# A change to a kernel

A Trainium2 kernel in raw Bass. Each change is traced through the code before it is run; then its result is given, and at the end why.

## The inputs

From the reference program:

~~~python
D_MODEL = 2048
BATCH = 1
SEQ = 256
DEPTH = 1
MOBA_HEADS = 8
MOBA_HEAD_DIM = 128
MOBA_WIDTH = MOBA_HEADS * MOBA_HEAD_DIM
MOBA_BLOCK = 256
MOBA_TOPK = 3
MOBA_Q_CHUNK = 64
PARTIAL_ROPE_DIM = MOBA_HEAD_DIM // 4
MLA_HEADS = 8
MLA_NOPE_DIM = 128
MLA_ROPE_DIM = 64
MLA_V_DIM = 128
MLA_Q_RANK = 512
MLA_KV_RANK = 256
MLA_WIDTH = MLA_HEADS * MLA_V_DIM
MLA_Q_BLOCK = 128
ROPE_THETA = 500000.0
D_FF = -(-8 * D_MODEL // (3 * 256)) * 256
EPS = 1e-6
N_BRANCHES = 2
IN_SIZES = (MOBA_WIDTH, MOBA_WIDTH, MOBA_WIDTH, MLA_Q_RANK, MLA_KV_RANK, MLA_ROPE_DIM, N_BRANCHES * D_MODEL)
IN_COLS = sum(IN_SIZES)
N_MIXERS = 4
HEAD_DIM = 64
N_HEADS = D_MODEL // HEAD_DIM
N_KV_HEADS = N_HEADS // 4
GQA_GROUP = N_HEADS // N_KV_HEADS
WINDOW = 128
Q_BLOCK = 128
DIFF_HEADS = D_MODEL // (2 * HEAD_DIM)
DIFF_V_DIM = 2 * HEAD_DIM
HGRN_HEAD_DIM = 128
HGRN_HEADS = D_MODEL // HGRN_HEAD_DIM
HGRN_CHUNK = 64
IDX_HEADS = 16
IDX_DIM = 64
TOPK_MAX = 256
D_FF_2 = 5632
CONV_WIDTH = 3
def setup_inputs(seed=0):
    out = dict(first_inputs(seed))
    for name, value in second_inputs(seed + 1).items():
        if name != "x":
            out[name + "_2"] = value
    return out
def setup_inputs(seed=0):
    import zlib
    import numpy as np
    out = dict(_drawn_inputs(seed))
    spreads = {}
    factors = {'attn_norm': 4.994, 'q_norm': 8.0, 'kv_norm': 7.242, 'swa_sinks_2': 3.174, 'ffn_norm': 8.0}
    for name, (base, spread) in spreads.items():
        noise = np.random.default_rng([zlib.crc32(name.encode()), seed]).standard_normal(out[name].shape)
        drawn = base * np.exp(spread * noise) if base else spread * noise
        out[name] = __import__('jax').numpy.asarray(drawn.astype(out[name].dtype))
    for name, factor in factors.items():
        out[name] = (out[name] * factor).astype(out[name].dtype)
    return out
~~~

## The kernel

This version passes the check below. Parts that the changes do not touch are left out, as marked.

~~~python
import math
from contextlib import ExitStack
import numpy as np
import concourse.bass as bass
from concourse import mybir
F32 = mybir.dt.float32
F32R = mybir.dt.float32r
BF16 = mybir.dt.bfloat16
I32 = mybir.dt.int32
ALU = mybir.AluOpType
ACT = mybir.ActivationFunctionType
AX = mybir.AxisListType.X
P = 128
D = 2048
S = 256
KT = D // P
FF = 5632
NF = FF // 512
FT = FF // P
EPS = 1e-6
NEG = -1.0e30
RAW = 4
RING = 3
MAGIC = 12582912.0
TWO_PI = 2 * math.pi
SUMS = (0, 1, 2)
PLAIN = (3, 4, 5, 6, 7)
NS = len(SUMS)
DU = ((4, 8, 12), (4, 8, 12, 16, 5, 9))
NU = len(DU[0]) + len(DU[1])
EXP = (4, 8, 12, 16, 5, 9)
VU = ((0, 1, 2, 3, 4, 5), (1, 2, 3, 4, 5, 6, 7))
VW = ((3, 3, 3, 3, 3, 3), (3, 3, 3, 3, 3, 4, 3))
VFIRST = (10, 3)
VCLOSE = ((20, 20), (21, 18))
VROWS = (0, 1, 2, 3, 4, 5, 6, 7)
VROW = (0, 1, 2, 3, 4, 5, 1, 2, 3, 4, 5, 6, 7)
VTILES = 5
FINE = (16, 17)
LAST = 4
QKV, G1, UQ, UKV, G2, BR, OUT, FFN = 16, 64, 96, 104, 108, 140, 172, 204
DN, IN2, PART, POST, REST, FF2, DN2, END = 380, 468, 516, 524, 540, 548, 724, 812
SQ = (8, 10, 12, 20, 28, 36, 44, 52, 60)
SQ_WIDTH = (D, 512, 256, D, D, D, D, D, D)
def weight_chunks():
    rows = []
    def product(stage, weight, cols, kt, k_from=0, groups=None):
        for g in groups or range(len(cols)):
            c, n = cols[g]
            for k in range(k_from, kt, 2):
                rows.append((stage, g, k, min(2, kt - k), n, weight, c))
# ... lines 52 to 90 left out
def network_chunks(chunks):
    return {(row[0], row[1], row[2] // 2): t for t, row in enumerate(chunks) if row[0] in ("gate", "up")}
# ... lines 93 to 131 left out
def down_chunks(chunks, stage="dn"):
    return {(row[1], row[2] // 2): t for t, row in enumerate(chunks) if row[0] == stage}
def unit_table():
    return [(st, 2 * h, p) for st, pairs in (("dn", DU), ("dn2", VU)) for h in range(2) for p in pairs[h]]
def down_units(chunks):
    at = {st: down_chunks(chunks, st) for st in ("dn", "dn2")}
    return {at[st][i + z, p]: (n, z) for n, (st, i, p) in enumerate(unit_table()) for z in range(2)}
def last_stands(chunks):
    at = down_chunks(chunks, "dn2")
    return [at[i, p] for kind, i, p in last_steps() if kind in "wc"]
def down_stands(chunks):
    at = down_chunks(chunks)
    return [at[i, p] for kind, i, p in down_steps() if kind in "wc"]
# ... lines 145 to 187 left out
def ring_slots(work):
    slot, before, used = [], [], {}
    for u, (_, t) in enumerate(work):
        z = min(range(RING + 1 if FFN <= t < IN2 or t >= DN2 else RING), key=lambda x: used.get(x, x - 100))
        slot.append(z)
        before.append(used.get(z))
        used[z] = u
    return slot, before
def raw_slots(chunks):
    slot, before, load, used, loads = [0] * END, [None] * END, [0] * END, {}, {}
# ... lines 198 to 202 left out
        elif t in units:
# ... lines 204 to 207 left out
        before[t] = used[z][1] if z in used else None
# ... lines 209 to 212 left out
EMPTIED_BY = {"c": "AA", "qkv": "AA", "g": "AV", "uq": "AV", "ukv": "AV", "a": "VV", "b": "VV", "out": "VV",
# ... lines 214 to 216 left out
    first, last, order = {}, {}, []
# ... lines 218 to 222 left out
        last[g] = t
    banks, before, rank, users = {}, {}, {}, {}
# ... lines 225 to 231 left out
        banks[g] = (2 * g[1], 2 * g[1] + 1) if g[0] == "dn2" else ((0, 1) if n % 2 == 0 else (2, 3))
        before[g] = users.get(banks[g])
        users[banks[g]] = g
    for g in sorted(before, key=lambda z: last[z]):
        for half in (1, 0) if g[0] == "up" else (0, 1):
# ... lines 237 to 240 left out
def side_steps(chunks):
    at = [[] for _ in range(END + 1)]
    def put(t, *step):
        at[t].append(step)
# ... lines 245 to 361 left out
    put(546, "three", 6)
    for name, i in (("busy", 0), ("rs", 6), ("update", 0), ("Ttr", 16), ("Tsp", 16), ("update", 4)):
        put(547, name, i)
    for t, name, i in ((548, "Ttr", 17), (548, "Tsp", 17), (548, "update", 1), (548, "sq6", 0),
                       (549, "gain", 3), (549, "Ttr", 18), (549, "Ttr", 19), (549, "Tsp", 18), (549, "Tsp", 19),
                       (549, "update", 2), (550, "sq6", 1), (550, "Ttr", 20), (550, "Ttr", 21), (551, "Tsp", 20),
                       (551, "Tsp", 21), (551, "gain", 4), (551, "update", 3), (551, "sq6", 2), (552, "sq6", 3), (552, "Ttr", 22), (552, "Ttr", 23),
                       (552, "rs", 7), (552, "Tsp", 22), (552, "Tsp", 23), (552, "zero", 0),
                       (553, "line", 0), (554, "line", 1)):
        put(t, name, i)
    for g in range(2 * NF):
        for f in range(4):
            for j in range(3 if g % 2 == 0 else 5):
# ... lines 375 to 397 left out
def form_order(chunks):
    rows, stand = {}, 0
    for kind, i, p in down_steps():
        if i < 2:
            rows.setdefault(p, stand)
        stand += kind in "wc"
    return sorted(rows.items(), key=lambda z: z[1])
SIDE_BANKS = {"bias": 1, "ctr": 1, "krtr": 1, "qktr": 1, "score": 1, "ptr": 1, "pv": 1, "uqtr": 1, "mktr": 1, "mtr": 1,
              "Ttr": 1, "htr": 1, "ktr": 1, "qtr": 1, "pscore": 2, "pptr": 2, "ppv": 1, "busy": 1}
def side_banks(steps, down):
    bank, before, last, n, free2 = {}, {}, {}, 0, []
# ... lines 409 to 428 left out
def pieces(v, n):
    out = []
    for _ in range(n):
        e = math.floor(math.log2(abs(v)))
        q = 2.0 ** (e - 11)
        p = math.floor(v / q) * q
        out.append(p)
        v -= p
    return out
class Seat:
    def __init__(self, eng):
        self.eng, self.seen = eng, {}
    def wait_ge(self, sem, value):
        assert value > 0
        if value > self.seen.get(sem.name, 0):
            self.seen[sem.name] = value
            self.eng.wait_ge(sem, value)
def build(nc, A):
    ctx = ExitStack()
    with ctx:
        def sb(name, shape, dt=F32):
            return ctx.enter_context(nc.sbuf_tensor(name, shape, dt))
        def region(name, floats):
            sb(name, [P, floats])
            return nc.sbuf_base - 4 * floats
        def at(name, reg, off, shape, dt=F32):
            return nc.alloc_sbuf_tensor_at(name, [P] + shape, dt, offset=reg + 4 * off)
        def sems(names):
            return [ctx.enter_context(nc.semaphore("s_" + n)) for n in names.split()]
# ... lines 458 to 460 left out
        WX = sb("WX", [P, 2, 1024], F32R)
        EXH0 = sb("EXH0", [P, 4, P], F32R)
        EXL0 = sb("EXL0", [P, 4, P], F32R)
        X = sb("X", [P, 2, D])
# ... lines 465 to 471 left out
        TT = at("TT", rT, 0, [KT, 2, S], F32R)
        Th, Tl = TT[:, :, 0, :], TT[:, :, 1, :]
        G = at("G", rH, 0, [4, 2, 2, 512])
        MT = at("MT", rH, 0, [4, 2, 4, S], F32R)
        XG = at("XG", rH, 8176, [16 + KT * S])
        GX, XT = XG[:, 0:16], XG[:, 16:].rearrange("p (k s) -> p k s", k=KT)
        YF = at("YF", rH, 8192, [16, S])
        CTh = at("CTh", rH, 12288, [6, S], F32R)
        CTl = at("CTl", rH, 13824, [6, S], F32R)
        QT = at("QT", rH, 15360, [8, S])
        KTt = at("KTt", rH, 17408, [8, S])
        V = at("V", rH, 19456, [2, 1024])
        QR = at("QR", rH, 21504, [4, S])
        KR = at("KR", rW, 2304, [2, S])
        S1 = at("S1", rW, 0, [4, 384])
        PT1 = at("PT1", rW, 1536, [2, 384])
        HF = at("HF", rH, 0, [FT, S])
        PB = at("PB", rH, 11264, [NS, 7, 512])
# ... lines 490 to 493 left out
        XS = at("XS", rW, 0, [2, 2, 512])
        HI = at("HI", rH, 11264, [FT, S], F32R)
        HL = at("HL", rH, 0, [FT, S], F32R)
        RX = at("RX", rT, 4096, [4, 1024])
        TD = at("TD", rW, 0, [2, 512])
        XD = [at("XD0", rT, 0, [4, P]), at("XD1", rW, 1024, [4, P])]
        XR = at("XR", rW, 1536, [2, S])
        EXD = [None, at("EXD1", rW, 2048, [2, 4, P], F32R), at("EXD2", rN, 0, [2, 4, P], F32R),
               at("EXD3", rN, 1024, [2, 4, P], F32R)]
        SD = at("SD", rR, 0, [3, 512])
        ST = at("ST", rN, 0, [3, 512])
        Hh = at("Hh", rH, 0, [FT, S], F32R)
        Hl = at("Hl", rH, 11264, [FT, S], F32R)
        SG = at("SG", rW, 0, [2, 512])
        HID = at("HID", rW, 1024, [2, 2, 512])
        U = at("U", rW, 0, [4, 258])
        SG2 = at("SG2", rW, 1032, [4, S])
        C = at("C", rW, 2056, [3, S])
        KH = at("KH", rH, 0, [8, S], F32R)
        KL = at("KL", rH, 2048, [8, S], F32R)
        MG = at("MG", rH, 0, [2, D])
        VV = at("VV", rH, 4096, [2, 8, 2, 64], F32R)
        QP = at("QP", rH, 6144, [4, 2, S], F32R)
        YH = at("YH", rH, 8192, [16, S], F32R)
        YL = at("YL", rH, 12288, [16, S], F32R)
        BT = at("BT", rH, 16384, [2, 8, S])
        S2a = at("S2a", rH, 20480, [2, 768])
        S2b = at("S2b", rW, 0, [2, 768])
        PH = at("PH", rW, 1536, [2, 768], F32R)
        PL = [at("PL0", rR, 0, [768], F32R), at("PL1", rC, 0, [768], F32R)]
        YS = at("YS", rH, 22016, [2, S])
        PR = at("PR", rT, 6144, [2, 2, 512])
        MG2 = at("MG2", rT, 0, [2, D])
        VX = at("VX", rT, 1024, [2, S])
        VS = at("VS", rT, 1536, [4, P])
        VD = at("VD", rT, 3072, [2, 512])
        VE = at("VE", rW, 0, [3, 2, 4, P], F32R)
        LG = at("LG", rT, 4096, [2, 512])
        DG = at("DG", rC, 0, [2, P])
        NAT = at("NAT", rN, 0, [2, 1024])
        GB = at("GB", rN, 0, [D])
        ident = sb("ident", [P, P])
        mask = at("mask", rC, 0, [384])
        freq = sb("freq", [P, 48])
        CS = at("CS", rC, 384, [2, 96])
        SN = at("SN", rC, 576, [2, 96])
        GT = sb("GT", [P, 118])
        GFN = sb("GFN", [P, 16])
        CW = sb("CW", [P, 3, 88])
        SK = sb("SK", [P, 32])
        SS = sb("SS", [P, 9, 8])
        MEAN = sb("MEAN", [P, 9, 2])
        RS = sb("RS", [P, 10, 2])
        MHALF = sb("MHALF", [P, 2])
        PF = sb("PF", [P, 2])
        AS = sb("AS", [P, 6, 16])
        JK = sb("JK", [P, 512], BF16)
        RA = at("RA", rR, 0, [2, P])
        RB = at("RB", rR, 256, [2, P])
        RP = at("RP", rR, 512, [2, P])
        PI = sb("PI", [P, 2], I32)
# ... lines 555 to 558 left out
        RI = RP[:, :, :].rearrange("p t s -> p (t s)")
        R = RI.rearrange("p (s t) -> p t s", t=2)
        rs_x, rs_q, rs_kv, rs_2, rs_3, rs_4, rs_5, rs_6, rs_7, rs_34 = (RS[:, i, :] for i in range(10))
        bank = [ctx.enter_context(nc.psum_tensor(f"bank{i}", [P, 512], F32)) for i in range(8)]
        lines = nc.dram_tensor("bias_lines", [32, 384], F32)
        scales = nc.dram_tensor("scale_line", [P, 2], F32)
        l_raw = sems("raw0 raw1 raw2 raw3")
        s_cast, s_lo, s_mm, s_half, s_emptyA, s_emptyV = sems("cast lo mm half emptyA emptyV")
# ... lines 567 to 572 left out
        l_cw, l_lines, l_gf, l_g1, l_g3, l_bt0, l_bt1, l_out = sems("cw lines gf g1 g3 bt0 bt1 out")
        s_sq, s_red, s_mean, s_rs, s_rs34, s_mhalf = sems("sq red mean rs rs34 mhalf")
# ... lines 575 to 583 left out
        s_wsum, s_fold = sems("wsum fold")
# ... lines 585 to 593 left out
        s_mg, s_upd, s_busy, l_line, l_R, l_first = sems("mg upd busy line R first")
# ... lines 595 to 601 left out
        upto = [0] + [step_of["w", t] + 1 if ("w", t) in step_of else None for t in range(END)]
# ... lines 603 to 608 left out
        def slot_freed(t):
            if ("w", t) in step_of:
                return s_lo, step_of["w", t] + 1
            if t in units:
                return s_lo, step_of["hf"[units[t][1]], t] + 1
            if chunks[t][0] == "up":
                return s_lo, step_of["F", t] + 1
            return s_tc, chunks[t][1] + 1
        def raw_at(t):
            z = rslot[t]
            if z < RAW:
                return raw[:, z, :]
            if t in units:
                return RX[:, z - RAW, :]
            c, up = divmod(z - RAW, 2)
            return PB[:, c, 3 + 2 * up:5 + 2 * up, :].rearrange("p k n -> p (k n)")
        def two(z):
            return z.rearrange("p (b n) -> p b n", b=2)
        def pair_of(t):
            return SUMS.index(chunks[t][2] // 2)
        def ex_of(c):
            return ((EXH0, EXL0), (EXH1, EXL1), (EXH2, EXL2))[c]
        def exd_of(n):
            return (EXH0, EXL0) if n % 4 == 0 else tuple(EXD[n % 4][:, z, :, :] for z in range(2))
        def ex_at(n):
            return EXP.index(DU[n // 3 > 0][n if n < 3 else n - 3])
        def unit_steps(n):
            st, i, p = table[n]
            return {kind: step_of[kind, down_at[st][i + (kind == "f"), p]] for kind in "cfbh"}
        def rows_free(r):
            return s_mm, unit_steps(NU + max(m for m, x in enumerate(VROW) if x == r))["h"] + 1
        def rows_of(r):
            if r % VTILES < 2:
                return tuple(z[:, :, :] for z in ((EXH0, EXL0), (EXH2, EXL2))[r % VTILES])
            return tuple(VE[:, r % VTILES - 2, z, :, :] for z in range(2))
        XS0, XSUM0, EX0, SNAP0, FOLD0, MG0 = 2 * NS + 2, 4 * NS + 24, NS + 6, 2 * NF + 2, 16, 4
        def merged(t, i):
            return MG2[:, t, 512 * i:512 * (i + 1)]
        def hi_at(u):
            return whi[:, slot[u], :] if slot[u] < RING else WX[:, 0, :]
        def lo_at(u):
            return wlo[:, slot[u], :] if slot[u] < RING else WX[:, 1, :]
        def whole(u):
            kind, t = work[u]
            if kind == "b":
                return (TD if t < DN2 else VD)[:, units[t][0] % 2, :]
            if kind == "H":
                return PB[:, pair_of(t), 0:2, :].rearrange("p k n -> p (k n)")
            if kind == "B":
                c = pair_of(t)
                return PB[:, c:c + 2, 2, :] if c + 1 < NS else PB[:, c, 2, :]
            return raw_at(t)[:, 0:chunks[t][3] * chunks[t][4]]
        def parted(z, src):
            return two(z) if len(src.shape) == 3 else z[:, 0:src.shape[-1]]
        def ahead(u, c):
            return c < len(work) and c <= u + RING and (slot_before[c] is None or slot_before[c] < u)
        first, last, order, banks, bank_before, emptied = groups_of(chunks)
# ... lines 666 to 693 left out
        def halves(z):
            return z.rearrange("p (t n) -> p t n", t=2)
        def emptied_at(g, half):
            by, value = emptied[g + (half,)]
            return (s_emptyA if by == "A" else s_emptyV), value
# ... lines 699 to 743 left out
        def bt_view(c, e, n):
            base = BT[:, c % 2, 2 * e:2 * e + 2, 0:n]
            pat = [list(z) for z in base.ap]
            pat[-1] = [-1, n]
            return bass.AP(base.tensor, base.offset + n - 1, pat)
        def nat_of(i):
            return NAT[:, i % 2, :]
        def ukv_nat(i):
            return halves(NAT[:, i // 2, 512 * (i % 2):512 * (i % 2) + 512])
        def turned(i, z):
            return i + 1 if i < FINE[0] else FINE[0] + 2 * (i - FINE[0]) + z + 1 if i in FINE else i + 1 + len(FINE)
        def y_parts(h):
            return (CTh[:, h, :], CTl[:, h, :]) if h < 6 else (Th[:, h, :], Tl[:, h, :])
        def sync_program(eng):
            sp = Seat(eng)
            def fetch(t):
                _, _, k0, a, n, name, c = chunks[t]
                if t in units and raw_before[t] < DN:
                    sp.wait_ge(s_mm, upto[DN])
                elif t in units and t >= DN2 and raw_before[t] < DN2:
                    sp.wait_ge(s_mm, upto[DN2])
                elif raw_before[t] is not None:
                    sp.wait_ge(*slot_freed(raw_before[t]))
                out = raw_at(t)[:, 0:a * n].rearrange("p (a n) -> p a n", a=a)
                eng.dma_start(out, w[name][:, k0:k0 + a, c:c + n]).then_inc(l_raw[rslot[t]], 16)
            def fetch_xt(j):
                c = slice(16 + 2 * j * S if j else 0, 16 + 2 * (j + 1) * S)
                eng.dma_start(XG[:, c], A["x_t"][:, c]).then_inc(l_xt[j], 16)
            x_v = A["x"].rearrange("b (t p) d -> p (b t) d", p=P)
            def fetch_x(c):
                eng.dma_start(X[:, :, 512 * c:512 * c + 512], x_v[:, :, 512 * c:512 * c + 512]).then_inc(l_x[c], 16)
# ... lines 775 to 803 left out
        def gpsimd_program(eng):
            po = Seat(eng)
            def row_rstd(r):
                if r:
                    po.wait_ge(s_rs, r)
                po.wait_ge(s_mean, r + 1)
                eng.tensor_tensor(RS[:, r, :], MEAN[:, r, :], MHALF[:, :], ALU.pow).then_inc(s_rs, 1)
            def load_bias(c):
                src = bass.AP(lines, 8 * c * 384, [[1, P], [384, 8], [1, S]])
                eng.dma_start(BT[:, c % 2, :, :], src).then_inc((l_bt0, l_bt1)[c % 2], 16)
            def heads_low(pairs):
                for i in pairs:
                    po.wait_ge(s_yhi2, i + 1)
                    eng.tensor_tensor(YL[:, i, :], YS[:, i % 2, :], YH[:, i, :].bitcast(F32),
                                      ALU.subtract).then_inc(s_Y2, 1)
# ... lines 819 to 822 left out
            eng.dma_start(PI[:, :], A["positions"].rearrange("b (t p) -> p (b t)", p=P),
                          allow_slow_non_contiguous=True).then_inc(l_pos, 16)
            po.wait_ge(l_raw[rslot[1]], 16)
            eng.dma_start(tb, A["rel_bias_table_2"]).then_inc(l_tb, 16)
            eng.dma_start(oh, A["c_bias"][:, 0:384]).then_inc(l_oh, 16)
            eng.dma_start(ng, A["c_bias"][:, 384:768]).then_inc(l_ng, 16)
            eng.dma_start(GT[:, :], A["gains_t"][:, 0:118]).then_inc(l_gains, 16)
            eng.dma_start(ident[:, :], A["c_main"][:, 0:128]).then_inc(l_ident, 16)
            po.wait_ge(s_mhalf, 2)
            eng.memset(KR[64:128, 0, :], 0.0).then_inc(s_kz, 1)
            po.wait_ge(s_kz, 1)
            eng.memset(KR[0:64, 1, :], 0.0).then_inc(s_kz, 1)
            po.wait_ge(s_kz, 2)
            po.wait_ge(s_biasln, 1)
            eng.dma_start(lines[:, :], oh).then_inc(l_lines, 16)
            row_rstd(0)
# ... lines 839 to 843 left out
            row_rstd(3)
            po.wait_ge(s_uqtr, 8)
            po.wait_ge(s_mktr, 4)
            po.wait_ge(s_mm, unit_steps(6)["h"] + 1)
            for z in range(2):
                po.wait_ge(*emptied_at(("up", NF - 1), z))
            eng.dma_start(GB[:, :], bass.AP(A["final_norm"].tensor, 0, [[0, P], [1, D]])).then_inc(l_gf, 16)
            row_rstd(4)
            po.wait_ge(s_mm, upto[IN2])
            po.wait_ge(l_lines, 16)
            po.wait_ge(s_rs, 5)
            load_bias(0)
            load_bias(1)
            row_rstd(5)
            po.wait_ge(s_pbias, 8)
            load_bias(2)
            heads_low(range(4))
            po.wait_ge(s_pbias, 16)
            load_bias(3)
            heads_low(range(4, 8))
            po.wait_ge(s_qtr, 8)
            eng.dma_start(GB[:, :], bass.AP(A["norm_g_2"].tensor, D, [[0, P], [1, D]])).then_inc(l_g1, 16)
            heads_low(range(8, 16))
            row_rstd(6)
            po.wait_ge(s_mg, 4)
            sem, value = emptied_at(("post", 1), 1)
            po.wait_ge(sem, value)
            row_rstd(7)
            po.wait_ge(l_R, 32)
            eng.dma_start(GB[:, :], bass.AP(A["norm_g_2"].tensor, 3 * D, [[0, P], [1, D]])).then_inc(l_g3, 16)
            for t in range(2):
                po.wait_ge(s_mean, 9 + t)
                eng.tensor_tensor(RS[:, 8, t:t + 1], MEAN[:, 8, t:t + 1], MHALF[:, 0:1], ALU.pow).then_inc(s_rs, 1)
        def scalar_program(eng):
            ac = Seat(eng)
            def copy(out, src, scale=1.0):
                return eng.activation(out, src, ACT.Copy, scale=scale)
            squares = [0]
            def square(src, r, col):
                if squares[0]:
                    ac.wait_ge(s_sq, squares[0])
                squares[0] += 1
                eng.activation(JK[:, 0:src.shape[-1]], src, ACT.Square,
                               accum_out=SS[:, r, col:col + 1]).then_inc(s_sq, 1)
            def cast(u):
                kind, t = work[u]
# ... lines 890 to 896 left out
                elif kind == "F":
                    ac.wait_ge(s_ta, NS * f + pair_of(t) + 1)
                else:
                    ac.wait_ge(l_raw[rslot[t]], 16 * raw_load[t])
                if slot_before[u] is not None:
                    ac.wait_ge(s_mm, slot_before[u] + 1)
                src = whole(u)
                eng.copy(parted(hi_at(u), src), src).then_inc(s_cast, 1)
            def first_T(j, *only):
                ac.wait_ge(l_xt[0], 16)
                if j:
                    ac.wait_ge(l_xt[j], 16)
                for k in only or (2 * j, 2 * j + 1):
                    copy(Th[:, k, :], XT[:, k, :], GX[:, k:k + 1]).then_inc(s_thi, 1)
            def empty(g):
# ... lines 912 to 964 left out
                elif st == "in2" and i in (0, 2):
                    ac.wait_ge(s_rs34, 1)
                    ac.wait_ge(s_xb, 8)
                    for t in range(2):
                        src = b[t].rearrange("p (g e) -> p g e", g=8)
                        out = (VV[:, t, :, 0, :] if i else
                               NAT[:, t, :].rearrange("p (g a e) -> p g a e", g=8, a=2)[:, :, 0, :])
                        copy(out, src, rs_34[:, t:t + 1]).then_inc(s_dupA, 1)
                elif st == "in2":
                    c = max(i - 2, 0)
# ... lines 975 to 980 left out
                elif st == "part":
                    ac.wait_ge(s_mm, upto[PART])
                    for t in range(2):
                        copy(PR[:, i - 2, t, :], b[t][:, :]).then_inc(s_emptyA, 1)
                elif st == "post":
                    for t in range(2):
                        if t == 0:
                            ac.wait_ge(s_half, main_no[g] + 1)
                        else:
                            ac.wait_ge(s_mm, upto[last[g] + 1])
                        square(b[t][:, :], 6, 4 * t + i)
                elif st == "dn2":
                    for t in range(2):
                        ac.wait_ge(*emptied_at(g, t))
                        square(merged(t, i), 8, 4 * t + i)
                elif st == "rest":
                    for t in range(2):
                        ac.wait_ge(*emptied_at(g, t))
                        square(PR[:, i - 2, t, :], 6, 4 * t + i)
            def side(name, i, t):
                if name == "trig":
                    if i == 4:
                        ac.wait_ge(s_ang, 11)
                        eng.activation(sn, ang, ACT.Sin, bias=0.0, scale=1.0).then_inc(s_sin, 1)
# ... lines 1005 to 1055 left out
                elif name == "ysplit":
                    ac.wait_ge(s_y, 2 * i + 2)
                    ac.wait_ge(s_mm, upto[G2 if i < 3 else BR])
                    for h in (2 * i, 2 * i + 1):
                        copy(y_parts(h)[0], YF[:, h, :]).then_inc(s_yhi, 1)
# ... lines 1061 to 1069 left out
                elif name == "Tsp":
                    ac.wait_ge(s_Ttr, turned(i, 0))
                    ac.wait_ge(s_mm, upto[(OUT, DN, PART)[i // 8]])
                    if 12 <= i < 16:
                        ac.wait_ge(s_mm, unit_steps(NU - 1)["h"] + 1)
                    if i >= 22:
                        ac.wait_ge(s_mg, 4)
                    b = bank[side_bank["Ttr", i, 0]]
                    gain = GT if i < 8 else (GFN if i < 16 else GT)
                    g0 = (16, 0, 80)[i // 8]
                    for z in range(2):
                        k = 2 * (i % 8) + z
                        if i in FINE:
                            b = bank[side_bank["Ttr", i, z]]
                            ac.wait_ge(s_Ttr, turned(i, z))
                        if 8 <= i < 16:
                            ac.wait_ge(s_gfn, 1)
                        copy(Th[:, k, :], b[:, z * S:(z + 1) * S], gain[:, g0 + k:g0 + k + 1]).then_inc(s_thi, 1)
                    if i in SUMS:
                        e = SUMS.index(i)
                        if e >= 2:
                            ac.wait_ge(s_ex, e - 1)
                        for z in range(2):
                            k = 2 * i + z
                            copy(XS[:, e % 2, 0, z * S:(z + 1) * S], b[:, z * S:(z + 1) * S],
                                 gain[:, g0 + k:g0 + k + 1]).then_inc(s_xs, 1)
                elif name == "ex1":
                    ac.wait_ge(s_xsum, 4 * i + 4)
# ... lines 1098 to 1110 left out
                elif name == "hsp":
                    ac.wait_ge(s_htr, i + 1)
                    if i == 0:
                        ac.wait_ge(s_mm, upto[FFN])
                    copy(HF[:, 2 * i:2 * i + 2, :].rearrange("p a s -> p (a s)"),
                         bank[side_bank["htr", i, 0]][:, :]).then_inc(s_H, 1)
# ... lines 1117 to 1256 left out
        def vector_program(eng):
# ... lines 1258 to 1269 left out
                def tab(z, lo, n):
                    return z[:, :, lo:lo + n].unsqueeze(2).to_broadcast([P, 2, nh, n])
# ... lines 1272 to 1278 left out
            def subtract(u):
                src = whole(u)
                ve.wait_ge(s_cast, u + 1)
                eng.tensor_tensor(parted(lo_at(u), src), src, parted(hi_at(u), src).bitcast(F32),
                                  ALU.subtract).then_inc(s_lo, 1)
            def first_T(j, *only):
                for k in only or (2 * j, 2 * j + 1):
                    ve.wait_ge(s_thi, k + 1)
                    eng.scalar_tensor_tensor(out=Tl[:, k, :], in0=XT[:, k, :], scalar=GX[:, k:k + 1],
                                             in1=Th[:, k, :].bitcast(F32), op0=ALU.mult,
                                             op1=ALU.subtract).then_inc(s_T, 1)
            def scaled(out, src, rs):
                return eng.tensor_scalar(out, src, rs, None, ALU.mult)
            def empty(g):
# ... lines 1293 to 1327 left out
                elif st in ("out", "dn"):
                    for t in range(2):
# ... lines 1330 to 1332 left out
                        else:
                            ve.wait_ge(s_fold, 8 * (i // 2) + 8)
                        eng.tensor_tensor(xs, b[t][:, :], xs, ALU.add).then_inc(s_emptyV, 1)
                elif st == "gate":
                    if i:
# ... lines 1338 to 1340 left out
                    if i == 0:
                        ve.wait_ge(s_ex, NS)
                    eng.tensor_tensor(SG[:, 0, :], b[0][:, :], ST[:, 0, :], ALU.add).then_inc(s_emptyV, 1)
                    eng.tensor_tensor(SG[:, 1, :], b[1][:, :], ST[:, 2, :], ALU.add).then_inc(s_emptyV, 1)
                elif st == "up":
                    if i >= 2:
                        ve.wait_ge(s_htr, 2 * (i - 2) + 2)
                    ve.wait_ge(s_sum, 2 * i + 2)
                    eng.tensor_tensor(HID[:, i % 2, 1, :], b[1][:, :], ST[:, 2, :], ALU.add).then_inc(s_emptyV, 1)
                    eng.tensor_tensor(HID[:, i % 2, 0, :], b[0][:, :], ST[:, 1, :], ALU.add).then_inc(s_emptyV, 1)
                    ve.wait_ge(s_silu, 2 * i + 2)
                    for z in (1, 0):
# ... lines 1353 to 1355 left out
                elif st == "in2" and i in (0, 2):
                    for t in range(2):
                        ve.wait_ge(s_dupA, i + t + 1)
                        src = b[t].rearrange("p (g e) -> p g e", g=8)
                        if i:
                            eng.scalar_tensor_tensor(out=VV[:, t, :, 1, :], in0=src, scalar=rs_34[:, t:t + 1],
                                                     in1=VV[:, t, :, 0, :].bitcast(F32), op0=ALU.mult,
                                                     op1=ALU.subtract).then_inc(s_emptyV, 1)
                        else:
                            scaled(NAT[:, t, :].rearrange("p (g a e) -> p g a e", g=8, a=2)[:, :, 1, :], src,
                                   rs_34[:, t:t + 1]).then_inc(s_emptyV, 1)
                elif st == "post":
                    for t in range(2):
                        cs_ = slice(512 * i, 512 * (i + 1))
                        ve.wait_ge(s_sq, SQ[5] + 2 * i + t + 1)
                        ve.wait_ge(l_g1, 16)
                        eng.tensor_tensor(MG[:, t, cs_], b[t][:, :], GB[:, cs_], ALU.mult).then_inc(s_emptyV, 1)
                elif st == "rest":
                    for t in range(2):
                        o = PR[:, i - 2, t, :]
                        if t == 0:
                            ve.wait_ge(s_half, main_no[g] + 1)
                        else:
                            ve.wait_ge(s_mm, upto[last[g] + 1])
                        ve.wait_ge(*emptied_at(("part", i), t))
                        eng.tensor_tensor(o, b[t][:, :], o, ALU.add).then_inc(s_emptyV, 1)
                elif st == "dn2" and i < 3:
                    for t in range(2):
                        sum_of(i, t)
            def sum_of(i, t):
                g = ("dn2", i)
                if t == 0:
                    ve.wait_ge(s_half, main_no[g] + 1)
                else:
                    ve.wait_ge(s_mm, upto[last[g] + 1])
                ve.wait_ge(s_snap, SNAP0 + i // 2 + 1)
                ve.wait_ge(s_fold, FOLD0 + 4 * (i // 2) + 4)
                m = merged(t, i)
                eng.tensor_tensor(m, bank[banks[g][t]][:, :], m, ALU.add).then_inc(s_emptyV, 1)
            def gain_of(i, t):
                m = merged(t, i)
                ve.wait_ge(l_g3, 16)
                ve.wait_ge(s_sq, SQ[7] + 2 * i + t + 1)
                eng.tensor_tensor(m, m, GB[:, 512 * i:512 * (i + 1)], ALU.mult).then_inc(s_mg, 1)
            def mean_of_three(r):
                ve.wait_ge(s_sq, SQ[r] - 2)
                eng.reduce_sum(MEAN[:, r, :], SS[:, r, :].rearrange("p (t n) -> p t n", n=4)[:, :, 0:3],
                               AX).then_inc(s_red, 1)
                ve.wait_ge(s_red, r + 1)
                eng.tensor_scalar(MEAN[:, r, :], MEAN[:, r, :], 1.0 / SQ_WIDTH[r], EPS, ALU.mult,
                                  ALU.add).then_inc(s_red, 1)
            def mean_of(r):
                n = (SQ[r] - (SQ[r - 1] if r else 0)) // 2
                ve.wait_ge(s_sq, SQ[r])
                if r == 6:
                    ve.wait_ge(s_red, r + 2)
                    eng.scalar_tensor_tensor(out=MEAN[:, r, :], in0=SS[:, r, 3:8:4], scalar=1.0 / SQ_WIDTH[r],
                                             in1=MEAN[:, r, :], op0=ALU.mult, op1=ALU.add).then_inc(s_mean, 1)
                    return
                eng.reduce_sum(MEAN[:, r, :], SS[:, r, 0:2 * n].rearrange("p (t n) -> p t n", n=n),
                               AX).then_inc(s_red, 1)
                ve.wait_ge(s_red, r + 1 if r < 6 else r + 2)
                eng.tensor_scalar(MEAN[:, r, :], MEAN[:, r, :], 1.0 / SQ_WIDTH[r], EPS, ALU.mult,
                                  ALU.add).then_inc(s_mean, 1)
            def update(c):
                if c in (0, 4):
                    parts, c = ((0, 128), (128, 256)) if c == 0 else ((256, 512),), 0
                else:
                    parts = ((512 * c, 512 * (c + 1)),)
                for lo, hi in parts:
                    for t in range(2):
                        ve.wait_ge(s_rs, 7)
                        if c >= 2:
                            ve.wait_ge(s_mg, 2 * (c - 2) + t + 1)
                        else:
                            ve.wait_ge(*emptied_at(("post", c), t))
                        ve.wait_ge(s_xb, 8)
                        eng.scalar_tensor_tensor(out=X[:, t, lo:hi], in0=MG[:, t, lo:hi], scalar=rs_5[:, t:t + 1],
                                                 in1=X[:, t, lo:hi], op0=ALU.mult, op1=ALU.add).then_inc(s_upd, 1)
            def trig(i):
# ... lines 1436 to 1454 left out
                elif i == 3:
                    PIF = 3.1415925
# ... lines 1457 to 1472 left out
            def side(name, i, t):
# ... lines 1474 to 1481 left out
                        ve.wait_ge(l_gains, 16)
                        eng.tensor_tensor(GFN[:, :], GT[:, 32:48], GT[:, 48:64], ALU.mult).then_inc(s_gfn, 1)
                elif name == "three":
                    mean_of_three(i)
                elif name == "rs":
                    mean_of(i)
                    if i == 5:
                        ve.wait_ge(s_rs, 6)
                        eng.tensor_tensor(rs_34, rs_3, rs_4, ALU.mult).then_inc(s_rs34, 1)
                elif name == "csp":
                    b = bank[side_bank["ctr", i, 0]]
                    for z in range(2):
                        k = 2 * i + z
# ... lines 1495 to 1810 left out
                    o = bank[side_bank["ppv", i, 0]]
                    for z in range(2):
                        ve.wait_ge(s_yt, 2 * i + 2)
                        p = slice(64 * z, 64 * z + 64)
                        eng.tensor_tensor(YS[p, i % 2, :], o[p, S * z:S * z + S], YS[p, i % 2, :], ALU.add).then_inc(s_ys, 1)
                elif name == "gain":
                    for c, z in (((2, 0), (2, 1)), ((3, 0),), ((3, 1),))[i - 2]:
                        cs_ = slice(512 * c, 512 * (c + 1))
                        ve.wait_ge(*emptied_at(("rest", c), z))
                        ve.wait_ge(l_g1, 16)
                        eng.tensor_tensor(MG[:, z, cs_], PR[:, c - 2, z, :], GB[:, cs_], ALU.mult).then_inc(s_mg, 1)
                elif name == "update":
                    update(i)
# ... lines 1824 to 1894 left out
            def ending_of_three():
                m = MEAN[:, 8, 1:2]
                ve.wait_ge(s_sq, SQ[8] - 1)
                eng.reduce_sum(m, SS[:, 8, 4:7], AX).then_inc(s_red, 1)
                ve.wait_ge(s_red, reds + 2)
                eng.tensor_scalar(m, m, 1.0 / SQ_WIDTH[8], EPS, ALU.mult, ALU.add).then_inc(s_red, 1)
            def ending(t):
                m = MEAN[:, 8, t:t + 1]
                ve.wait_ge(s_sq, SQ[8] - 1 + t)
                if t == 1:
                    ve.wait_ge(s_red, reds + 3)
                    eng.scalar_tensor_tensor(out=m, in0=SS[:, 8, 7:8], scalar=1.0 / SQ_WIDTH[8], in1=m, op0=ALU.mult,
                                             op1=ALU.add).then_inc(s_mean, 1)
                    return
                eng.reduce_sum(m, SS[:, 8, 0:4], AX).then_inc(s_red, 1)
                ve.wait_ge(s_red, reds + 1)
                eng.tensor_scalar(m, m, 1.0 / SQ_WIDTH[8], EPS, ALU.mult, ALU.add).then_inc(s_mean, 1)
            def last_gain(t):
                ve.wait_ge(l_g3, 16)
                ve.wait_ge(*emptied_at(("dn2", 3), t))
                eng.tensor_tensor(LG[:, t, :], merged(t, 3), GB[:, 1536:D], ALU.mult).then_inc(s_mg, 1)
            def output(t, c):
                xs = slice(512 * c, 512 * (c + 1))
                ve.wait_ge(s_rs, 9 + t)
                ve.wait_ge(s_mg, MG0 + 2 * c + t + 1)
                eng.scalar_tensor_tensor(out=X[:, t, xs], in0=merged(t, c) if c < 3 else LG[:, t, :], scalar=rs_7[:, t:t + 1],
                                         in1=X[:, t, xs], op0=ALU.mult, op1=ALU.add).then_inc(s_fin, 1)
            def diagonal(t):
                ve.wait_ge(s_rs, 9 + t)
                eng.tensor_scalar(DG[:, t, :], ident[:, :], rs_7[:, t:t + 1], None, ALU.mult).then_inc(s_krdup, 1)
            sum_of(3, 0)
            last_gain(0)
            ending(0)
            ending_of_three()
            diagonal(0)
            for c in range(3):
                output(0, c)
            sum_of(3, 1)
            last_gain(1)
            ending(1)
            diagonal(1)
            for c in range(1, 4):
                output(1, c)
        def tensor_program(eng):
            pe = Seat(eng)
            def operand(st, k):
# ... lines 1941 to 1986 left out
            def hidden(k):
                pe.wait_ge(s_F, form_rank[k // 2] + 1)
                return HI[:, k, :], HL[:, k, :]
# ... lines 1990 to 1997 left out
                def rows(k, half):
                    parts = hidden(k) if st == "dn" else operand(st, k)
                    return tuple(z[:, half * P:(half + 1) * P] for z in parts)
                def sums_of_rows(z):
                    if st == "dn2":
                        r = VROW[n - NU]
                        pe.wait_ge(s_ex, EX0 + r + 1)
                        return tuple(y[:, z - 1, :] for y in rows_of(r))
                    e = ex_at(n)
                    pe.wait_ge(s_ex, NS + e + 1)
                    return tuple(y[:, z - 1, :] for y in exd_of(e))
# ... lines 2009 to 2036 left out
                def rows(k, half):
                    ts = slice(half * P, (half + 1) * P)
                    return Th[:, k, ts], Tl[:, k, ts]
                def sums_of_rows(e, z):
                    return tuple(y[:, z - 1, :] for y in ex_of(e))
# ... lines 2042 to 2069 left out
            def stream(u):
# ... lines 2071 to 2078 left out
                    pe.wait_ge(s_lo, u + 1)
                ends = last[g] == t
                opens = st == "up" and t == num["up", i, PLAIN[0]]
                for ts_ in ((0,), (1,)) if ends or opens else ((0, 1),):
                    if opens and ts_ == (1,):
                        pe.wait_ge(s_sum, 2 * i + 2)
                    for kk in range(a):
                        if u < 3 and kk == 1:
                            pe.wait_ge(s_lo, u + 1)
                        lh, ll = hidden(k0 + kk) if st == "dn" else operand(st, k0 + kk)
                        stop = ends and kk == a - 1
                        for half in ts_:
                            start, chain = begins(g, half), st == "up" and half == 1
# ... lines 2092 to 2096 left out
                        mm.then_inc(s_half, 1)
                mm.then_inc(s_mm, 1)
            def stream_last(ends):
                g = ("dn2", 3)
                for half in range(2):
                    o, ts = bank[banks[g][half]], slice(half * P, (half + 1) * P)
                    for u in ends:
                        k0 = chunks[work[u][1]][2]
                        hi, lo = two(hi_at(u)), two(lo_at(u))
                        pe.wait_ge(s_lo, u + 1)
                        for kk in range(2):
                            lh, ll = operand("dn2", k0 + kk)
                            eng.matmul(o[:, :], lh[:, ts], hi[:, kk, :], start=False, stop=False)
# ... lines 2110 to 2115 left out
            def stream_t(u):
# ... lines 2117 to 2122 left out
                if first[g] == t:
                    no = wide_no[g]
                    if no == 0:
                        for z in (2, 3):
                            for half in range(2):
                                pe.wait_ge(*emptied_at(("rest", z), half))
                    elif no == 1:
                        for z in range(4, 8):
# ... lines 2131 to 2146 left out
            def take(name, i, b=0):
                use = (name, i, b)
                if side_before[use]:
                    pe.wait_ge(*side_freed(side_before[use]))
                return bank[side_bank[use]]
            def turn(out, src):
                return eng.transpose(out, src, ident[:, :])
# ... lines 2154 to 2359 left out
        PAIR_PARTS = ((0, 128), (128, 256), (256, 512), (512, 768))
        UPD_AT = ((5, 6), (7, 8), (9, 10), (11, 12))
        def pair_scores(i):
            return (S2a if i % 4 < 2 else S2b)[:, i % 2, :]
        def conv_bank(i):
            g, f = divmod(i, 4)
            return (("gate2", "val2")[g % 2], g // 2), f
        def conv_tile(i):
            g, f = divmod(i, 4)
            return (g % 2) * FT + 4 * (g // 2) + f
        def conv_done(i):
            k = 4 * (i // 8) + i % 4 + 1
            return (s_H2, k) if i // 4 % 2 else (s_sg2, k)
        block = ctx.enter_context(nc.Block())
        @block.sync
        def _(eng):
            sync_program(eng)
        @block.gpsimd
        def _(eng):
            gpsimd_program(eng)
        @block.scalar
        def _(eng):
            scalar_program(eng)
        @block.vector
        def _(eng):
            vector_program(eng)
        @block.tensor
        def _(eng):
            tensor_program(eng)
# ... lines 2389 to 2409 left out
_INS = ["x", "positions", "w_in", "w_uq", "w_ukv", "w_branch_a", "w_branch_b", "w_out", "w_gate", "w_up", "w_down",
        "final_norm", "rel_bias_table_2", "norm_g_2", "ffn_w_up_2", "ffn_w_down_2", "swa_w_in_2", "swa_w_out_2",
        "swa_sinks_2"]
def column_rows(a):
    return a.reshape(-1, P).T
def kernel(**inputs):
# ... lines 2416 to 2429 left out
    for name, a in arrays.items():
        feed[f"in_{name}_dram"] = a
        args[name] = nc.dram_tensor(f"in_{name}_dram", a.shape, _mybir.dt.from_np(a.dtype), kind="ExternalInput").ap()
    args["out"] = nc.dram_tensor("out_0_dram", (1, S, D), F32, kind="ExternalOutput").ap()
# ... lines 2434 to 2437 left out
~~~

## The check

Each version is built for the chip and then run in the instruction-level simulator with its race detector on. The run must end, and the outputs must be finite and agree with the reference within bounds. A version can fail by a data race, a semaphore race, a deadlock, NaN or inf, wrong values, a read of memory that it has not written, or a refusal by the build. The simulator fills memory that was never written with NaN and refuses most reads of bytes that still belong to an earlier tile.

## Change 1, to the kernel above

~~~diff
--- before.py
+++ after.py
@@ -365,7 +365,7 @@
     for t, name, i in ((548, "Ttr", 17), (548, "Tsp", 17), (548, "update", 1), (548, "sq6", 0),
                        (549, "gain", 3), (549, "Ttr", 18), (549, "Ttr", 19), (549, "Tsp", 18), (549, "Tsp", 19),
                        (549, "update", 2), (550, "sq6", 1), (550, "Ttr", 20), (550, "Ttr", 21), (551, "Tsp", 20),
-                       (551, "Tsp", 21), (551, "gain", 4), (551, "update", 3), (551, "sq6", 2), (552, "sq6", 3), (552, "Ttr", 22), (552, "Ttr", 23),
+                       (551, "Tsp", 21), (551, "update", 3), (551, "sq6", 2), (552, "sq6", 3), (552, "Ttr", 22), (552, "Ttr", 23),
                        (552, "rs", 7), (552, "Tsp", 22), (552, "Tsp", 23), (552, "zero", 0),
                        (553, "line", 0), (554, "line", 1)):
         put(t, name, i)
@@ -641,7 +641,7 @@
             if r % VTILES < 2:
                 return tuple(z[:, :, :] for z in ((EXH0, EXL0), (EXH2, EXL2))[r % VTILES])
             return tuple(VE[:, r % VTILES - 2, z, :, :] for z in range(2))
-        XS0, XSUM0, EX0, SNAP0, FOLD0, MG0 = 2 * NS + 2, 4 * NS + 24, NS + 6, 2 * NF + 2, 16, 4
+        XS0, XSUM0, EX0, SNAP0, FOLD0, MG0 = 2 * NS + 2, 4 * NS + 24, NS + 6, 2 * NF + 2, 16, 3
         def merged(t, i):
             return MG2[:, t, 512 * i:512 * (i + 1)]
         def hi_at(u):
@@ -865,7 +865,8 @@
             eng.dma_start(GB[:, :], bass.AP(A["norm_g_2"].tensor, D, [[0, P], [1, D]])).then_inc(l_g1, 16)
             heads_low(range(8, 16))
             row_rstd(6)
-            po.wait_ge(s_mg, 4)
+            po.wait_ge(s_mg, 3)
+            po.wait_ge(*emptied_at(("rest", 3), 1))
             sem, value = emptied_at(("post", 1), 1)
             po.wait_ge(sem, value)
             row_rstd(7)
@@ -991,10 +992,18 @@
                         square(b[t][:, :], 6, 4 * t + i)
                 elif st == "dn2":
                     for t in range(2):
+                        if (i, t) == (3, 1):
+                            ac.wait_ge(s_mm, upto[END])
+                            square(b[t][:, :], 8, 4 * t + i)
+                            continue
                         ac.wait_ge(*emptied_at(g, t))
                         square(merged(t, i), 8, 4 * t + i)
                 elif st == "rest":
                     for t in range(2):
+                        if (i, t) == (3, 1):
+                            ac.wait_ge(s_mm, upto[last[g] + 1])
+                            square(b[t][:, :], 6, 4 * t + i)
+                            continue
                         ac.wait_ge(*emptied_at(g, t))
                         square(PR[:, i - 2, t, :], 6, 4 * t + i)
             def side(name, i, t):
@@ -1073,7 +1082,8 @@
                     if 12 <= i < 16:
                         ac.wait_ge(s_mm, unit_steps(NU - 1)["h"] + 1)
                     if i >= 22:
-                        ac.wait_ge(s_mg, 4)
+                        ac.wait_ge(s_mg, 3)
+                        ac.wait_ge(*emptied_at(("rest", 3), 1))
                     b = bank[side_bank["Ttr", i, 0]]
                     gain = GT if i < 8 else (GFN if i < 16 else GT)
                     g0 = (16, 0, 80)[i // 8]
@@ -1377,6 +1387,10 @@
                             ve.wait_ge(s_half, main_no[g] + 1)
                         else:
                             ve.wait_ge(s_mm, upto[last[g] + 1])
+                        if (i, t) == (3, 1):
+                            ve.wait_ge(l_g1, 16)
+                            eng.tensor_tensor(MG[:, t, 1536:D], b[t][:, :], GB[:, 1536:D], ALU.mult).then_inc(s_emptyV, 1)
+                            continue
                         ve.wait_ge(*emptied_at(("part", i), t))
                         eng.tensor_tensor(o, b[t][:, :], o, ALU.add).then_inc(s_emptyV, 1)
                 elif st == "dn2" and i < 3:
@@ -1425,7 +1439,9 @@
                 for lo, hi in parts:
                     for t in range(2):
                         ve.wait_ge(s_rs, 7)
-                        if c >= 2:
+                        if (c, t) == (3, 1):
+                            ve.wait_ge(*emptied_at(("rest", 3), 1))
+                        elif c >= 2:
                             ve.wait_ge(s_mg, 2 * (c - 2) + t + 1)
                         else:
                             ve.wait_ge(*emptied_at(("post", c), t))
@@ -1814,7 +1830,7 @@
                         p = slice(64 * z, 64 * z + 64)
                         eng.tensor_tensor(YS[p, i % 2, :], o[p, S * z:S * z + S], YS[p, i % 2, :], ALU.add).then_inc(s_ys, 1)
                 elif name == "gain":
-                    for c, z in (((2, 0), (2, 1)), ((3, 0),), ((3, 1),))[i - 2]:
+                    for c, z in (((2, 0), (2, 1)), ((3, 0),))[i - 2]:
                         cs_ = slice(512 * c, 512 * (c + 1))
                         ve.wait_ge(*emptied_at(("rest", c), z))
                         ve.wait_ge(l_g1, 16)
@@ -1911,8 +1927,12 @@
                 eng.tensor_scalar(m, m, 1.0 / SQ_WIDTH[8], EPS, ALU.mult, ALU.add).then_inc(s_mean, 1)
             def last_gain(t):
                 ve.wait_ge(l_g3, 16)
-                ve.wait_ge(*emptied_at(("dn2", 3), t))
-                eng.tensor_tensor(LG[:, t, :], merged(t, 3), GB[:, 1536:D], ALU.mult).then_inc(s_mg, 1)
+                if t == 0:
+                    ve.wait_ge(*emptied_at(("dn2", 3), t))
+                else:
+                    ve.wait_ge(s_mm, upto[END])
+                src = bank[banks["dn2", 3][1]][:, :] if t else merged(0, 3)
+                eng.tensor_tensor(LG[:, t, :], src, GB[:, 1536:D], ALU.mult).then_inc(s_mg, 1)
             def output(t, c):
                 xs = slice(512 * c, 512 * (c + 1))
                 ve.wait_ge(s_rs, 9 + t)
@@ -1929,7 +1949,6 @@
             diagonal(0)
             for c in range(3):
                 output(0, c)
-            sum_of(3, 1)
             last_gain(1)
             ending(1)
             diagonal(1)
@@ -2082,6 +2101,9 @@
                 for ts_ in ((0,), (1,)) if ends or opens else ((0, 1),):
                     if opens and ts_ == (1,):
                         pe.wait_ge(s_sum, 2 * i + 2)
+                    if g == ("rest", 3) and ts_ == (1,):
+                        pe.wait_ge(*emptied_at(("part", 3), 1))
+                        eng.matmul(bank[banks[g][1]][:, :], ident[:, :], PR[:, 1, 1, :], start=False, stop=False)
                     for kk in range(a):
                         if u < 3 and kk == 1:
                             pe.wait_ge(s_lo, u + 1)
@@ -2100,6 +2122,9 @@
                 g = ("dn2", 3)
                 for half in range(2):
                     o, ts = bank[banks[g][half]], slice(half * P, (half + 1) * P)
+                    if half == 1:
+                        pe.wait_ge(s_fold, FOLD0 + 8)
+                        eng.matmul(o[:, :], ident[:, :], merged(1, 3), start=False, stop=False)
                     for u in ends:
                         k0 = chunks[work[u][1]][2]
                         hi, lo = two(hi_at(u)), two(lo_at(u))
~~~

### Trace

1. The hunks, in order.
 - `side_steps`: drops `(551, "gain", 4)`.
 - `MG0` goes from 4 to 3 (`s_mg`).
 - GpSimd: the g3 load of `GB` waits `s_mg` 3 plus `emptied_at(("rest", 3), 1)`.
 - ScalarE `empty`: for (3, 1), in dn2 and in rest, the squares read the bank `b[1]`.
 - ScalarE `Tsp`, i >= 22: the same pair of waits as GpSimd.
 - VectorE `rest` (3, 1): multiplies the bank by `GB` into `MG[:, 1, 1536:2048]`, incrementing `s_emptyV`.
 - `update` (3, 1): waits that emptied count.
 - `gain`: tuple shortened.
 - `last_gain(1)`: reads the bank; `sum_of(3, 1)` is removed.
 - TensorE `stream` and `stream_last`: an identity matmul adds `PR[:, 1, 1, :]` or `merged(1, 3)`.

2. `s_mg` count.
 - Gains 2 and 3 now give (2,0)=1, (2,1)=2, (3,0)=3. `update` waits `2 * (c - 2) + t + 1`: 1, 2 and 3 for those, and (3,1) takes the emptied count instead of 4.
 - `output` waits `MG0 + 2 * c + t + 1`. With MG0 = 3, (0,0) waits 4, (2,1) waits 9, (3,0) waits 10 and (3,1) waits 11.
 - Three early gains, six from `gain_of` (its calls are left out), then `last_gain(0)`=10 and `last_gain(1)`=11. The shift is uniform. The three printed waits for 4 (GpSimd, `Tsp`, `update`) were all replaced, so no wait is left one too high.

3. `s_emptyV` count. In `rest` (3, 1) the old add incremented once and the new multiply increments once, before `continue`, so later values stand. The removed `sum_of(3, 1)` drops one increment, for the last half of the last dn2 group. Its two printed readers, the ScalarE square and `last_gain(1)`, now wait `s_mm`. No printed wait still needs it. `groups_of` is partly left out.

4. Identity matmul in rest.
 - `ts_ == (1,)` arises alone only when `ends or opens`, and `opens` needs `st == "up"`, so it runs once, in the last chunk of ("rest", 3).
 - REST..FF2 is 540..548, eight chunks for groups 2 and 3, so earlier chunks have already begun half 1. `start=False` therefore adds onto written columns: the Trainium skill's page on PSUM says a matmul without `first_mm` accumulates where the bit is set.
 - Operands: `ident` is F32 [128,128] and `PR[:, 1, 1, :]` is F32 [128,512]; both are SBUF and one bank is written. `ident.T @ PR` is PR itself. The later real matmuls carry `stop`.
 - PR was written by the ScalarE `part` copy, and `emptied_at(("part", 3), 1)` waits for it. That copy follows PART's chunks, long past, so there is no cycle.

5. Does the new result equal the old? Old: PR = bank + PR, square of PR, then MG = PR*GB. New: the bank holds the sum, the square reads it, and MG = bank*GB. Column `4 * t + i` = 7 is still read by `SS[:, r, 3:8:4]`. VectorE takes one PSUM input, which is legal; `GB` is in SBUF.

6. MG written earlier, near chunk 548 instead of 551. `MG[:, 1, 1536:2048]` is floats 3584..4095 of rH, shared with `KL`. KL serves the second attention's scores, whose output feeds the `part`, `post` and `rest` products. `post` already writes other parts of MG over KH and KL, so those reads precede REST. `update(3)` then waits for the write.

7. GB and PR reuse.
 - The g3 load overwrites GB after `s_mg` 3, the rest (3,1) multiply and post 1, so every reader of g1 has finished.
 - `Tsp` i=22 writes `Th` for k=12, 13 at rT float 12*512 = 6144, where PR begins. The PE read of PR precedes the `s_mm` that the multiply waits for, so the emptied wait covers it. The gain of (3,0) is third in `s_mg`. This closes.

8. Can PE overwrite the rest bank while ScalarE still squares it? `s_emptyV` does not imply that the square is done, and `stream_t` waits only for emptied ("rest", 2..3).
 - The square (3,1) is number 36 of `s_sq`: post takes 29..32, rest 2 takes 33..34, rest 3 takes 35..36.
 - `mean_of(6)` waits SQ[6] = 36, `row_rstd(6)` raises `s_rs` to 7, and every `update` waits 7. The transposes of updated X, and `Tsp` after them, follow; FF2 operands come from those. So the FF2 write is ordered after the square.

9. Two readers of one bank. In rest (3,1) ScalarE and VectorE both wait `upto[last[g] + 1]` and may read the bank together; at the end `square(b[t]...)` and `last_gain(1)` do the same after `upto[END]`.
 - The PSUM page says that on silicon two engines reading one bank × quadrant raise `PSUM_COLLISION`. This is a real hazard on the chip. Under the check, the question is whether two reads count as a race.
 - Printed evidence: `Tsp` copies both z halves of one bank, incrementing `s_thi` after each, then SUMS rows read that bank again for XS. The VectorE low part must read the same bank, and the printed style (`ve.wait_ge(s_thi, k + 1)` per k in `first_T`, the per-z loop in `csp`) points to its starting while ScalarE is on the next half. Those VectorE lines are left out, so this is evidence, not proof.
 - `post` orders its VectorE read after `s_sq`, but that is also needed there because its `s_emptyV` frees the bank for both readers. No write is unordered in either new place. The doubt remains.

10. `stream_last`. Half 1 waits `s_fold` FOLD0 + 8 = 24, the value `sum_of(3, t)` used (16 + 4*1 + 4). The `s_snap` wait is not repeated on PE; a fold into `merged(1, 3)` would naturally follow the snap, but those lines are left out. The surrounding matmuls already use `start=False`, so the bank was begun. The fold likely does not depend on half 1 of this final stretch, since the old VectorE order took it before `sum_of(3, 0)`.

11. Ending. `last_gain(1)` waits `upto[END]`, set from chunk 811; the old code waited `upto[last[g] + 1]` for dn2 group 3, which ends there if 811 is its last chunk (`last_steps` is left out). `ending(1)` waits SQ[8] = 60, the same count of squares, and `s_red` is untouched. LG is written before `output(1, 3)`, which waits `s_mg` 11. `merged(1, 3)` is no longer overwritten after PE reads it.

12. Weighing. Counts, values and buffer reuse all close. The riskiest new access is the ScalarE square of the rest bank beside the VectorE multiply; reuse of that bank is closed by `ve.wait_ge(s_sq, SQ[r])` ahead of `s_rs` 7. What stays open is the pair of simultaneous reads, a bank conflict if the detector counts reads against reads, and second the unseen fold and snap order. The forecast is a pass, with a data race as the alternative.

Verdict before the run: it passes the check (chance of passing: 62 in 100).

### Result

The version failed with a data race.

~~~text
PsumBankConflict: PSUM bank conflict (core 0): Activation READ(bank3) and the earlier DVE READ(bank3) both use PSUM bank 3, partitions 0-31, and nothing orders them: the earlier instruction is DVE instruction #1482 and engine Activation is only synchronized with DVE instructions through #1481.
Prior Instruction I-9040 : DVE TensorTensor wait:S[s_mm]>=621 out=[dt.float32@MG_91_set+3584:[[4096, 128], [1, 512]]] in=[dt.float32@bank3_set:[[512, 128], [1, 512]], dt.float32@GB_112_set+1536:[[2048, 128], [1, 512]]] op=AluOpType.mult  update:S[s_emptyV]++1
Current Instruction I-4661 : ACT Activation wait:S[s_sq]>=43 out=[dt.bfloat16@JK_set:[[512, 128], [1, 512]], dt.float32@SS_set+55:[[72, 128], [1, 1]]] in=[dt.float32@bank3_set:[[512, 128], [1, 512]], 0, 1, 0] func=ActivationFunctionType.Square  update:S[s_sq]++1
~~~

## Trying a fix

Step 9 found this: I-9040 is the `rest` (3, 1) multiply, and I-4661, whose output is `SS` column 55, is the square; both read bank 3. `last_gain(1)` and square 60 repeat the slip. VectorE needs `s_sq` waits, as in `post`, so freeing bank 3 also covers the square.

~~~diff
--- before.py
+++ after.py
@@ -1389,4 +1389,5 @@
                             ve.wait_ge(s_mm, upto[last[g] + 1])
                         if (i, t) == (3, 1):
+                            ve.wait_ge(s_sq, SQ[6])
                             ve.wait_ge(l_g1, 16)
                             eng.tensor_tensor(MG[:, t, 1536:D], b[t][:, :], GB[:, 1536:D], ALU.mult).then_inc(s_emptyV, 1)
@@ -1932,4 +1933,5 @@
                 else:
                     ve.wait_ge(s_mm, upto[END])
+                    ve.wait_ge(s_sq, SQ[8])
                 src = bank[banks["dn2", 3][1]][:, :] if t else merged(0, 3)
                 eng.tensor_tensor(LG[:, t, :], src, GB[:, 1536:D], ALU.mult).then_inc(s_mg, 1)
~~~

Squares 44 and 60 end their rows, so waits for `SQ[6]` and `SQ[8]` order each square before the VectorE read. Neither square waits for that read, and `mean_of(6)` and `ending(1)` wait for the same counts soon after, so a deadlock is unlikely. No count changes. The main risk is a second fault hidden by the first, such as the left-out snap and fold order before `stream_last`. A pass is likelier. Chance of passing: 82 in 100.

The patched version passed the check.

The pass bears out that the two waits give the order that the detector asked for. The run does not test either wait alone; the one in `last_gain(1)` answers no message, only the printed lines. The patch is a cure: in both places VectorE starts its read after ScalarE's square has completed. It gives up the overlap of those two reads and keeps the rest of the change. The patched version was not run on a chip.

## Why change 1 failed

The rule, from the Trainium skill's page on PSUM: two engines on one bank and quadrant at the same time conflict, read against read included. Before the change VectorE alone read the bank in these two places, and ScalarE squared `PR` or `merged(1, 3)` in SBUF after `emptied_at(g, t)`. A chip would be harmed if the reads overlap, which the common wait on `s_mm` does not prevent: that page measured `PSUM_COLLISION` and mostly wrong read data.

The trace in hindsight. Step 9 found the exact pair and the page's rule, then left it as a doubt after "No write is unordered in either new place". Its supporting evidence was poor: `first_T` reads `XT` in SBUF, so its per-`k` waits show nothing about sharing a bank. Printed code pointed the other way. `post` waits `ve.wait_ge(s_sq, SQ[5] + 2 * i + t + 1)` and `in2` waits `ve.wait_ge(s_dupA, i + t + 1)` before VectorE reads the bank that ScalarE just read. For `in2`, i = 0, the two write different parts of `NAT`, so no data passes from one to the other: the wait keeps the two reads of the bank apart, and it lets VectorE's `s_emptyV` stand for both readers.

Step 8 also miscounted: SQ[6] is 44, not 36. Post takes squares 37 to 40, rest 2 takes 41 and 42, rest 3 takes 43 and 44. Its conclusion about reuse survives, and in the patched version `s_emptyV` covers the square as well.

The second pair that step 9 named, `square(b[t][:, :], 8, 4 * t + i)` beside `last_gain(1)`, is also unordered by the printed lines of the failing version, whose message names only the first pair.

To carry over. When a change makes two engines read a PSUM bank directly instead of one evacuating it to SBUF first, look for a wait, direct or through a chain of other engines, that puts one read after the other; a common wait on the matmul does not order the two reads, and two unordered reads in one bank and quadrant are a conflict.
